# A change to a kernel

A Trainium2 kernel in raw Bass. Each change is traced through the code before it is run; then its result is given, and at the end why.

## The inputs

From the reference program:

~~~python
D_MODEL = 1024
BATCH = 1
SEQ = 512
DEPTH = 1
GDN_HEADS = 8
GDN_HEAD_DIM = 128
GDN_WIDTH = GDN_HEADS * GDN_HEAD_DIM
CONV_WIDTH = 4
GDN_CHUNK = 64
FOX_HEADS = 16
FOX_HEAD_DIM = 64
FOX_WIDTH = FOX_HEADS * FOX_HEAD_DIM
FOX_BLOCK = 128
D_FF = -(-8 * D_MODEL // (3 * 256)) * 256
EPS = 1e-6
IN_SPLITS = (
    GDN_WIDTH, GDN_WIDTH, GDN_WIDTH,
    GDN_WIDTH,
    GDN_HEADS, GDN_HEADS,
    FOX_WIDTH, FOX_WIDTH, FOX_WIDTH,
    FOX_HEADS,
    FOX_WIDTH,
    D_MODEL, D_MODEL,
)
D_IN = sum(IN_SPLITS)
kernel_name = "hybrid_gdn_fox_gated_merge"
_drawn_inputs = setup_inputs
def setup_inputs(seed: int = 0) -> dict:
    key = jax.random.key(seed)
    ks = jax.random.split(key, 20)
    f32 = jnp.float32
    def dense(k, fan_in, fan_out):
        return jax.random.normal(k, (DEPTH, fan_in, fan_out), f32) * fan_in ** -0.5
    def gain(k, n):
        return 1.0 + 0.02 * jax.random.normal(k, (DEPTH, n), f32)
    x = jax.random.normal(ks[0], (BATCH, SEQ, D_MODEL), f32)
    dt = jnp.exp(jax.random.uniform(ks[5], (DEPTH, GDN_HEADS), f32,
                                    minval=np.log(1e-3), maxval=np.log(1e-1)))
    return {
        "x": x,
        "norm_mix_w": gain(ks[1], D_MODEL),
        "w_in": dense(ks[2], D_MODEL, D_IN),
        "conv_w": jax.random.normal(ks[3], (DEPTH, CONV_WIDTH, 3 * GDN_WIDTH), f32) * CONV_WIDTH ** -0.5,
        "a_log": jnp.log(jax.random.uniform(ks[4], (DEPTH, GDN_HEADS), f32, minval=1.0, maxval=16.0)),
        "dt_bias": dt + jnp.log(-jnp.expm1(-dt)),
        "gdn_norm_w": gain(ks[6], GDN_HEAD_DIM),
        "fox_f_bias": jax.random.uniform(ks[7], (DEPTH, FOX_HEADS), f32, minval=1.0, maxval=4.0),
        "w_branch_a": dense(ks[8], GDN_WIDTH, D_MODEL),
        "w_branch_b": dense(ks[9], FOX_WIDTH, D_MODEL),
        "w_out": dense(ks[10], D_MODEL, D_MODEL),
        "norm_ffn_w": gain(ks[11], D_MODEL),
        "w_gate": dense(ks[12], D_MODEL, D_FF),
        "w_up": dense(ks[13], D_MODEL, D_FF),
        "w_down": dense(ks[14], D_FF, D_MODEL),
        "norm_final_w": 1.0 + 0.02 * jax.random.normal(ks[15], (D_MODEL,), f32),
    }
def setup_inputs(seed=0):
    import zlib
    import numpy as np
    out = dict(_drawn_inputs(seed))
    spreads = {}
    factors = {'norm_mix_w': 4.354, 'gdn_norm_w': 8.0, 'norm_ffn_w': 13.378, 'norm_final_w': 8.189}
    for name, (base, spread) in spreads.items():
        noise = np.random.default_rng([zlib.crc32(name.encode()), seed]).standard_normal(out[name].shape)
        drawn = base * np.exp(spread * noise) if base else spread * noise
        out[name] = __import__('jax').numpy.asarray(drawn.astype(out[name].dtype))
    for name, factor in factors.items():
        out[name] = (out[name] * factor).astype(out[name].dtype)
    return out
~~~

## The kernel

This version passes the check below. Parts that the changes do not touch are left out, as marked.

~~~python
from contextlib import ExitStack
import concourse.bass as bass
from concourse import mybir
ALU = mybir.AluOpType
ACT = mybir.ActivationFunctionType
AX = mybir.AxisListType
F32 = mybir.dt.float32
F32R = mybir.dt.float32r
BF16 = mybir.dt.bfloat16
P = 128
EPS = 1e-6
NEG = -1e30
def hybrid_block(nc, x, norm_mix_w, w_in, conv_w, a_log, dt_bias, gdn_norm_w, fox_f_bias, w_branch_a,
                 w_branch_b, w_out, norm_ffn_w, w_gate, w_up, w_down, norm_final_w, out):
    _, T, D = x.shape
    DK = gdn_norm_w.shape[1]
    H = a_log.shape[1]
    FH = fox_f_bias.shape[1]
# ... lines 19 to 21 left out
    C = P
    TT, KT, FT = T // P, D // P, F // P
# ... lines 24 to 45 left out
    FILLS = (6, 4, 35, 24, 5, 5, 4, 5, 4, 4, 4)
    LINE = 32
    BS = 16
    NB = P // BS
    with ExitStack() as ctx:
        def sem(name):
            return ctx.enter_context(nc.semaphore(name))
        def keep(name, shape, dt=F32):
            return ctx.enter_context(nc.sbuf_tensor(name, shape, dt))
        h_hi = keep("h_hi", [P, KT, T], F32R)
        h_lo = keep("h_lo", [P, KT, T], F32R)
        raw = keep("raw", [P, 4, UNIT])
        w_hi = keep("w_hi", [P, 2, UNIT], F32R)
        w_lo = keep("w_lo", [P, 2, UNIT], F32R)
        mixT = keep("mixT", [P, KT, T])
        ident = keep("ident", [P, P])
        step = keep("step", [P, 7 * P])
# ... lines 63 to 69 stand in the diff
        mask_b = keep("mask_b", [P, P], BF16)
        half_neg = keep("half_neg", [P, LINE])
        prm = keep("prm", [P, P])
        gate = keep("gate", [P, 2, T])
        tmp = keep("tmp", [P, 2, T])
        ss = keep("ss", [P, LINE])
        ms_half = keep("ms_half", [P, LINE])
        ms = keep("ms", [P, LINE])
        rstd = keep("rstd", [P, LINE])
        with ExitStack() as part:
            def sb(name, shape, dt=F32):
                return part.enter_context(nc.sbuf_tensor(name, shape, dt))
# ... lines 82 to 87 left out
        with ExitStack() as part:
            def sb(name, shape, dt=F32):
                return part.enter_context(nc.sbuf_tensor(name, shape, dt))
            pad_gdn = sb("pad_gdn", [P, LINE])
            qkv = sb("qkv", [P, NCONV, T])
# ... lines 93 to 100 stand in the diff
            Vb = sb("Vb", [P, H, C])
            qk = sb("qk", [P, H, C])
            qkT = sb("qkT", [P, H, C])
            S = sb("S", [P, H, DK])
            Lc = sb("Lc", [P, H, BS])
            Le = sb("Le", [P, H, BS])
            Wb = sb("Wb", [P, H, BS])
            Lq = sb("Lq", [P, H, 2 * BS])
            Em = sb("Em", [P, H, 2 * BS])
            prod = sb("prod", [P, H, BS])
            ofn = sb("ofn", [P, H, C])
            gv = sb("gv", [P, TT, 3 * H])
            gabs = sb("gabs", [P, TT, 3 * H])
            sp = sb("sp", [P, TT, 3 * H])
# ... lines 115 to 121 stand in the diff
            cum = sb("cum", [FH, T])
            ksum = sb("ksum", [P, 2 * H])
            nsum = sb("nsum", [P, 2 * H])
            rn = sb("rn", [P, 2 * H])
            bn = sb("bn", [P, H])
            bn2 = sb("bn2", [P, H])
            c1 = sb("c1", [P, H])
# ... lines 129 to 135 stand in the diff
        with ExitStack() as part:
            def sb(name, shape, dt=F32):
                return part.enter_context(nc.sbuf_tensor(name, shape, dt))
# ... lines 139 to 146 left out
            with ExitStack() as exact:
                probs = exact.enter_context(nc.sbuf_tensor("probs", [P, 2 * NS], F32))
# ... lines 149 to 160 left out
        with ExitStack() as part:
            def sb(name, shape, dt=F32):
                return part.enter_context(nc.sbuf_tensor(name, shape, dt))
# ... lines 164 to 167 left out
        with ExitStack() as part:
            def sb(name, shape, dt=F32):
                return part.enter_context(nc.sbuf_tensor(name, shape, dt))
# ... lines 171 to 178 left out
        ps = ctx.enter_context(nc.psum_tensor("ps", [P, 8, 512], F32))
# ... lines 180 to 186 left out
        consts_ready = sem("consts_ready")
# ... lines 188 to 202 left out
        gate_step = sem("gate_step")
        gate_sums = sem("gate_sums")
        gexp_ready = sem("gexp_ready")
        cum_taken = sem("cum_taken")
        cum_stored = sem("cum_stored")
        conv_seed = sem("conv_seed")
# ... lines 209 to 215 stand in the diff
        norm_sum = sem("norm_sum")
        k_sums = sem("k_sums")
        q_sums = sem("q_sums")
# ... lines 219 to 231 left out
        gm_ready = sem("gm_ready")
        D_done = sem("D_done")
# ... lines 234 to 238 left out
        Kd_ready = sem("Kd_ready")
        Vb_ready = sem("Vb_ready")
        G_done = sem("G_done")
        qk_done = sem("qk_done")
        L_ready = sem("L_ready")
        qk_ready = sem("qk_ready")
        Z_ready = sem("Z_ready")
        qk_turned = sem("qk_turned")
        qkT_ready = sem("qkT_ready")
        Y_done = sem("Y_done")
        Y_ready = sem("Y_ready")
        Zd_done = sem("Zd_done")
        Zd_added = sem("Zd_added")
        T_turned = sem("T_turned")
        T_ready = sem("T_ready")
        ks_done = sem("ks_done")
        qs_done = sem("qs_done")
        X_ready = sem("X_ready")
        qs_ready = sem("qs_ready")
        w_done = sem("w_done")
        w_ready = sem("w_ready")
        qkw_done = sem("qkw_done")
        S_done = sem("S_done")
        o_ready = sem("o_ready")
        S_ready = sem("S_ready")
# ... lines 264 to 333 left out
        def led(s, n):
            return n + LEAD[s]
        block = ctx.enter_context(nc.Block())
        def heads(t):
            return t.unsqueeze(2).broadcast_to([P, t.shape[1], C])
        def half(t, q):
            return t[:, 4 * q:4 * q + 4, :]
        def half_Y(q):
            return Yn[:, 4 * q:4 * q + 4, 0:C // 2]
        def banks(b, n=1):
            return ps[:, b:b + n, :]
        def half_bank(b):
            return ps[:, b, 0:256].rearrange("p (h c) -> p h c", h=4)
        def odd(t, n):
# ... lines 348 to 353 stand in the diff
            return ps[:, b, :].rearrange("p (h c) -> p h c", h=4)
        ROW_AT = {}
        for bank, some in ((4, (1, 2, 3, 4, 5, 6, 7, 8, 10)), (5, (9, 11, 12, 13, 14)), (0, (15,))):
# ... lines 357 to 361 left out
        QUADS = [slice(q, q + 2 * BS) for q in range(0, P, 2 * BS)]
# ... lines 363 to 446 left out
        def _(pool):
            pool.memset(ident[:, :], 0.0).then_inc(consts_ready, 1)
            pool.memset(step[:, :], 1.0).then_inc(consts_ready, 1)
# ... lines 450 to 456 stand in the diff
            pool.memset(wsm[:, :, 32:P], 0.0).then_inc(wsm_zero, 1)
            pool.memset(own_neg[:, 0:NB], -1.0).then_inc(consts_ready, 1)
            pool.wait_ge(consts_ready, 10)
            def select(t, pattern, base, cm, op, fill):
                return pool.affine_select(out=t, in_=t, compare_op=op, fill=fill, base=base, pattern=pattern,
                                          channel_multiplier=cm)
            select(ident[:, :], [[-1, P]], 0, 1, ALU.not_equal, 1.0).then_inc(consts_ready, 1)
            def power(dst, src, n):
                return pool.tensor_tensor(dst, src, half_neg[:, 0:n], ALU.pow)
            def low_part(q, r):
                pool.wait_ge(w_high, 4 * q + r + 1)
                pool.tensor_tensor(w_lo[:, r % 2, :], raw[:, r, :], w_hi[:, r % 2, :], ALU.subtract)\
# ... lines 469 to 478 left out
            select(step[:, :], [[1, 7 * P]], -3 * P, -1, ALU.is_ge, 0.0).then_inc(consts_ready, 1)
            select(after[:, :], [[-1, P]], 0, 1, ALU.is_gt, 0.0).then_inc(consts_ready, 1)
            select(low[:, :], [[-1, P]], 0, 1, ALU.is_ge, 0.0).then_inc(consts_ready, 1)
            tri = tri_neg[:, :].rearrange("p (b j) -> p b j", j=BS)
            select(tri, [[-BS, NB], [-1, BS]], 0, 1, ALU.is_gt, 0.0).then_inc(consts_ready, 1)
            pool.wait_ge(consts_ready, 15)
            select(tri, [[BS, NB], [0, BS]], BS - 1, -1, ALU.is_ge, 0.0).then_inc(consts_ready, 1)
            row_power(2)
            row_power(3)
# ... lines 488 to 501 stand in the diff
            units(QKV0 + 1, NCONV // 4 - 1)
            low_part(GATE0, 0)
            low_part(GATE0, 1)
            def ahead(c, u):
# ... lines 506 to 519 stand in the diff
                pool.wait_ge(k_sums, c + 1)
                power(rn[:, H:2 * H], nsum[:, H:2 * H], H).then_inc(rk_ready, 1)
                pool.wait_ge(E_masked, c + 1)
                pool.wait_ge(row_step, c * 3 + 2)
                pool.tensor_tensor(Eb[:, :, :], E[:, :, :], heads(bn2[:, :]), ALU.mult).then_inc(Eb_ready, 1)
# ... lines 525 to 570 left out
        def _(act):
            def high_part(q, r, first=False):
# ... lines 573 to 575 left out
                act.activation(w_hi[:, r % 2, :], raw[:, r, :], ACT.Copy).then_inc(w_high, 1)
# ... lines 577 to 618 left out
            act.wait_ge(gate_sums, 2)
            act.activation(cum[:, :], ps[0:FH, 6, :], ACT.Copy).then_inc(cum_taken, 1)
# ... lines 621 to 625 left out
            act.wait_ge(gate_sums, 2)
# ... lines 627 to 629 left out
            def decay(c):
                act.wait_ge(D_done, c * 2 + 2)
# ... lines 632 to 638 left out
            def fill_done(c, u):
                q, r = GATE0 + (c * FILL + u) // 4, (c * FILL + u) % 4
                high_ahead(q, r)
                act.wait_ge(unit_done, 4 * q + r + 1)
                s = gate_stored[u % 2]
                act.wait_ge(s, led(s, c * (16 * FILL // 2) + 16 * (u // 2)))
                act.activation(gate[:, u % 2, :], ps[:, 6 + u % 2, :], ACT.Copy if u >= 2 else ACT.Silu)\
                    .then_inc(fill_taken, 1)
                act.wait_ge(fill_taken, led(fill_taken, c * FILL + u + 1))
                act.dma_start(gate_dram[u // 2, c * 2 + u % 2], gate[:, u % 2, :]).then_inc(s, 16)
            def chunk(c):
                if c > 0:
                    o_out(c - 1)
                for a in range(2):
                    act.wait_ge(k_turned, c * 2 + a + 1)
                    act.activation(half(Tm, a), bank4(a), ACT.Square).then_inc(k_squared, 1)
                for a in range(2):
                    act.wait_ge(q_turned, c * 2 + a + 1)
                    act.activation(half(qk, a), bank4(2 + a), ACT.Square).then_inc(q_squared, 1)
                if c > 0:
                    fill_done(c - 1, 5)
                fill_done(c, 0)
                for a in range(2):
                    act.wait_ge(qk_turned, c * 2 + a + 1)
                    act.activation(half(qkT, a), bank4(2 + a), ACT.Copy).then_inc(qkT_ready, 1)
                fill_done(c, 1)
                act.wait_ge(W_done, c + 1)
# ... lines 666 to 677 stand in the diff
                        .then_inc(T_ready, 1)
                for a in range(2):
                    act.wait_ge(Y_done, c * 6 + 4 + a + 1)
                    act.activation(half_Y(a)[0:64], half_bank(2 + a)[0:64], ACT.Copy, scale=-1.0)\
                        .then_inc(Y_ready, 1)
                for a in range(2):
                    act.wait_ge(Zd_done, c * 6 + 4 + a + 1)
# ... lines 685 to 692 stand in the diff
                    act.wait_ge(w_done, led(w_done, c * 2 + a + 1))
                    act.activation(half(w, a), bank4(2 + a), ACT.Copy).then_inc(w_ready, 1)
                act.wait_ge(o_ready, led(o_ready, c * 2 + 2))
# ... lines 696 to 698 left out
                fill_done(c, 4)
                if c == TT - 1:
                    fill_done(c, 5)
# ... lines 702 to 705 left out
            def fox(i, products, attention):
# ... lines 707 to 718 left out
                if products:
# ... lines 720 to 723 left out
                    act.activation(vT[:, :], ps[:, 0, :], ACT.Copy).then_inc(v_taken, 1)
# ... lines 725 to 731 left out
                if products:
# ... lines 733 to 739 left out
                    for h in range(2):
                        for v in range(2):
                            act.activation(k2[v * FD:(v + 1) * FD, h, :], ps[h * FD:(h + 1) * FD, 2, :],
                                           ACT.Copy).then_inc(k_taken, 1)
# ... lines 744 to 817 left out
        def _(dve):
            def copy(dst, src):
                return dve.tensor_copy(dst, src)
# ... lines 821 to 849 left out
            copy(wsm_hi[:, :, :], wsm[:, :, :]).then_inc(wsm_high, 1)
            dve.wait_ge(consts_ready, 11)
# ... lines 852 to 856 left out
            def conv(q, r):
                dve.wait_ge(conv_seed, q * 4 + r + 1)
                for n in range(1, TAPS):
                    if n > 1:
                        dve.wait_ge(conv_tap, q * 12 + 3 * r + n - 1)
                    dve.scalar_tensor_tensor(
                        out=cv[:, r % 2, n:T], in0=ps[:, r, 0:T - n],
                        scalar=prm[:, bass.ds(q * 4 + ((TAPS - 1 - n) * NCONV + r), 1)],
                        in1=cv[:, r % 2, n:T], op0=ALU.mult, op1=ALU.add).then_inc(conv_tap, 1)
# ... lines 866 to 870 left out
            for r in range(4):
                conv(1, r)
                if r == 0:
                    dve.wait_ge(small_back, 1)
                    dve.tensor_tensor(gv[:, :, 0:H], small[:, :, 0:H],
                                      bias_dt[:, :].unsqueeze(1).broadcast_to([P, TT, H]), ALU.add)\
                        .then_inc(small_taken, 1)
                    dve.scalar_tensor_tensor(out=gv[:, :, H:3 * H], in0=small[:, :, 2 * H:32], scalar=-1.0,
                                             in1=bias_ff[:, :].unsqueeze(1).broadcast_to([P, TT, FH]),
                                             op0=ALU.mult, op1=ALU.subtract).then_inc(small_taken, 1)
                    copy(gb[:, :, :], small[:, :, H:2 * H]).then_inc(small_taken, 1)
                if r == 2:
                    dve.wait_ge(gate_exp, 5)
                    dve.scalar_tensor_tensor(out=sp[:, :, :], in0=gv[:, :, :], scalar=0.0, in1=gabs[:, :, :],
                                             op0=ALU.max, op1=ALU.add).then_inc(gate_step, 1)
                    dve.tensor_scalar(gb[:, :, :], gb[:, :, :], 1.0, None, ALU.add).then_inc(gate_step, 1)
                    dve.wait_ge(gate_step, 2)
                    dve.reciprocal(beta[:, :].rearrange("p (t h) -> p t h", t=TT), gb[:, :, :])\
                        .then_inc(gate_step, 1)
                    dve.scalar_tensor_tensor(out=g[:, :].rearrange("p (t h) -> p t h", t=TT),
# ... lines 891 to 902 stand in the diff
            dve.wait_ge(gexp_ready, 1)
            dve.wait_ge(conv_out, NCONV)
            def decay_cut(c):
                dve.wait_ge(E_exp, c + 1)
                for q in QUADS:
                    dve.tensor_tensor(Em[q, :, :], E[q, :, q], tri32[q].unsqueeze(1).broadcast_to([2 * BS, H, 2 * BS]),
                                      ALU.mult).then_inc(E_cut, 1)
            def wide(t, shape):
                return t.unsqueeze(1).broadcast_to(shape)
            STEPS = 2 * (BS - 1)
            def chunk(c):
# ... lines 914 to 922 stand in the diff
                dve.wait_ge(q_squared, c * 2 + 2)
                dve.tensor_reduce(ksum[:, 0:H], qk[:, :, :], AX.X, ALU.add).then_inc(norm_sum, 1)
                dve.wait_ge(norm_sum, c * 2 + 2)
                dve.tensor_scalar(nsum[:, 0:H], ksum[:, 0:H], EPS, None, ALU.add).then_inc(q_sums, 1)
                dve.tensor_scalar(Wb[:, :, :], wide(eye[:, 0:BS], [P, H, BS]), -1.0, None, ALU.mult)\
# ... lines 928 to 933 left out
                dve.scalar_tensor_tensor(out=c1[:, :], in0=bn2[:, :], scalar=-1.0, in1=gexp[:, 0, hc],
# ... lines 935 to 938 left out
                for a in range(2):
                    dve.wait_ge(v_turned, c * 2 + a + 1)
                    dve.tensor_tensor(half(Vb, a), bank4(4 + a), heads(bn[:, 4 * a:4 * a + 4]), ALU.mult)\
                        .then_inc(Vb_ready, 1)
# ... lines 943 to 948 left out
                for a in range(2):
                    dve.tensor_tensor(half(L, a), bank4(2 + a), half(Eb, a), ALU.mult).then_inc(L_ready, 1)
                dve.wait_ge(Lq_ready, c * 4 + 4)
                dve.tensor_tensor(Lc[:, :, :], Lq[:, :, 0:BS], Lq[:, :, BS:2 * BS], ALU.add).then_inc(Lc_step, 1)
# ... lines 953 to 956 left out
                for a in range(2):
                    dve.wait_ge(qk_done, c * 2 + a + 1)
                    dve.tensor_tensor(half(qk, a), bank4(a), half(E, a), ALU.mult).then_inc(qk_ready, 1)
                dve.wait_ge(Lc_step, c * 2 + 2)
                dve.wait_ge(Vb_ready, c * 2 + 2)
                def spread(row):
                    dve.stream_shuffle(ROW_AT[row], Le[:, :, 0:row + 1],
                                       [lane // BS * BS + row for lane in range(2 * BS)]).then_inc(rows_made, 1)
# ... lines 965 to 967 left out
                for row in range(1, BS):
                    at = step0 + 2 * (row - 1)
                    dve.wait_ge(rows_made, c * (BS - 1) + row)
                    dve.wait_ge(fs_step, at)
                    dve.tensor_tensor(prod[:, :, 0:row + 1], ROW_AT[row], Wb[:, :, 0:row + 1], ALU.mult)\
                        .then_inc(fs_step, 1)
                    if row + 2 < BS:
                        spread(row + 2)
                    dve.wait_ge(fs_step, at + 1)
                    dve.tensor_reduce(Wb[:, :, row:row + 1].rearrange("p h o -> p (h o)"), prod[:, :, 0:row + 1],
                                      AX.X, ALU.add).then_inc(fs_step, 1)
                dve.wait_ge(fs_step, step0 + STEPS)
                dve.sem_inc(W_done, 1)
# ... lines 981 to 1010 stand in the diff
                                             in1=bank4(4 + h // 4)[:, h % 4, :], op0=ALU.mult,
                                             op1=ALU.add).then_inc(S_ready, 1)
                dve.wait_ge(rq_ready, c + 1)
                dve.wait_ge(o_squared, c + 1)
                dve.tensor_reduce(oss[:, :], ofn[:, :, :], AX.X, ALU.add).then_inc(o_summed, 1)
# ... lines 1016 to 1020 left out
                dve.tensor_scalar(oss[:, :], oss[:, :], 1.0 / (DK * DK), EPS, ALU.mult, ALU.add)\
# ... lines 1022 to 1026 left out
                dve.wait_ge(o_ready, led(o_ready, c * 2 + 2))
                dve.tensor_tensor(ofn[:, :, :], o[:, :, :], heads(osc[:, :]), ALU.mult).then_inc(of_ready, 1)
# ... lines 1029 to 1033 left out
            def fox(i, products, attention):
                if attention:
# ... lines 1036 to 1057 left out
                    dve.tensor_scalar(efo, efo, 1.0, None, ALU.add).then_inc(fo_step, 1)
                    dve.wait_ge(fo_step, 2 * i - 1)
                    dve.reciprocal(efo, efo).then_inc(fo_step, 1)
                if products:
                    dve.wait_ge(q_taken, 2 * i + 2)
                    for h in range(2):
                        dve.scalar_tensor_tensor(out=q2[FD:P, h, :], in0=ps[h * FD:(h + 1) * FD, 1, :],
                                                 scalar=FD ** -0.5, in1=q2[0:FD, h, :].bitcast(F32),
                                                 op0=ALU.mult, op1=ALU.subtract).then_inc(q_ready, 1)
# ... lines 1067 to 1174 left out
        def _(pe):
            def turn(dst, src):
                return pe.transpose(dst, src, ident[:src.shape[0], :src.shape[0]])
            def turn_rows():
                for t in range(TT):
                    pe.wait_ge(x_scaled, t + 1)
                    for k in range(KT):
                        if (t, k) == (0, KT - 1):
                            pe.wait_ge(prm_ready, 1)
                        last = turn(ps[:, k, t * P:(t + 1) * P], xn[:, t, k * P:(k + 1) * P])
                        if t == TT - 1:
                            last.then_inc(x_turned, 1)
# ... lines 1187 to 1193 left out
            def unit(q, r, hi, lo, tasks=(), last_input=None, at=None):
# ... lines 1195 to 1197 left out
                for n in range(len(PASSES)):
# ... lines 1199 to 1202 left out
                    last = product(r, slot(r), (hi, lo), n)
                last.then_inc(unit_done, 1)
                for task in tasks:
                    task()
            pe.wait_ge(consts_ready, 11)
            pe.wait_ge(prm_loaded, 64)
            turn(ps[:, 7, 0:NPRM], prm_rows[0:NPRM, :]).then_inc(prm_turned, 1)
# ... lines 1210 to 1213 left out
            def first_conv(r, lag):
# ... lines 1215 to 1219 left out
                for at, n in enumerate(order):
# ... lines 1221 to 1225 left out
                    last = pe.matmul(ps[:, r, :], slot(r)[wl][k], (h_hi, h_lo)[xl][:, k, :], start=(at == 0),
                                     stop=(at == len(order) - 1))
                last.then_inc(unit_done, 1)
# ... lines 1229 to 1234 left out
            for n in range(len(PASSES)):
                last = product(4, small_w, (h_hi, h_lo), n)
            last.then_inc(small_unit, 1)
            for r in range(4):
                conv(1, r)
                if r == 0:
                    pe.wait_ge(small_copied, 1)
# ... lines 1242 to 1248 stand in the diff
            last.then_inc(gate_sums, 1)
            for t in range(TT):
                last = pe.matmul(ps[0:FH, 6, :], sp[:, t, H:3 * H], step[:, (3 - t) * P:(3 - t) * P + T],
                                 start=(t == 0), stop=(t == TT - 1))
            last.then_inc(gate_sums, 1)
            with pe.Fori(2, NCONV // 4) as i:
                for r in range(4):
                    conv(i, r)
            pe.wait_ge(cum_taken, 1)
# ... lines 1258 to 1267 stand in the diff
                def qT(n):
                    return qkv[:, n, cols]
                def kT(n):
                    return qkv[:, H + n, cols]
                def vT_(n):
                    return qkv[:, 2 * H + n, cols]
                def fill(m):
                    for _ in range(m):
                        u, n = divmod(at[0], len(PASSES))
                        nn = c * FILL + u
                        q, r = GATE0 + nn // 4, nn % 4
                        if n == 0:
                            pe.wait_ge(w_low, 4 * q + r + 1)
                            pe.wait_ge(fill_taken, led(fill_taken, c * FILL + u - 1))
                        last = product(6 + u % 2, slot(r), (h_hi, h_lo), n)
                        if n == len(PASSES) - 1:
                            last.then_inc(unit_done, 1)
                        at[0] += 1
                def per_head(a, do, sem_):
                    for h in range(4):
                        last = do(h, 4 * a + h)
                    last.then_inc(sem_, 1)
# ... lines 1290 to 1292 left out
                for a in range(2):
                    per_head(a, lambda h, n: turn(bank4(a)[:, h, :], kT(n)), k_turned)
                pe.wait_ge(S_ready, led(S_ready, c * 8))
                for a in range(2):
                    per_head(a, lambda h, n: turn(bank4(4 + a)[:, h, :], vT_(n)), v_turned)
                pe.wait_ge(oT_ready, led(oT_ready, c * 2))
                for a in range(2):
                    per_head(a, lambda h, n: turn(bank4(2 + a)[:, h, :], qT(n)), q_turned)
                fill(FILLS[0])
                pe.wait_ge(q_squared, c * 2 + 2)
                for a in range(2):
# ... lines 1304 to 1310 stand in the diff
                pe.wait_ge(L_ready, c * 2 + 2)
                for a in range(2):
                    pe.wait_ge(qk_ready, c * 2 + a + 1)
                    per_head(a, lambda h, n: turn(bank4(2 + a)[:, h, :], qk[:, n, :]), qk_turned)
                fill(FILLS[3])
                pe.wait_ge(Z_left, c * (NB // 2) + NB // 2)
# ... lines 1317 to 1341 stand in the diff
                fill(FILLS[6])
                for a in range(2):
                    pe.wait_ge(T_ready, c * 6 + 4 + a + 1)
                    pe.wait_ge(Y_ready, c * 6 + 4 + a + 1)
# ... lines 1346 to 1366 stand in the diff
                    pe.wait_ge(o_ready, led(o_ready, c * 2 + 2))
                    decay(c + 1)
                fill(FILL * len(PASSES) - at[0])
            def o_turns(c):
                pe.wait_ge(of_ready, led(of_ready, c + 1))
                for a in range(2):
                    for h in range(4):
                        last = turn(bank4(2 + a)[:, h, :], ofn[:, 4 * a + h, :])
                    last.then_inc(of_turned, 1)
# ... lines 1376 to 1381 left out
            def fox(i, products, attention):
# ... lines 1383 to 1400 left out
                def probs_turn(h):
                    def go():
# ... lines 1403 to 1407 left out
                        for bank, parts in TURNED:
                            for k, col in parts:
                                for b in range(k, TT):
                                    s = START[h * TT + b] + k * P
                                    last = turn(ps[:, bank, col + (b - k) * P:col + (b - k + 1) * P], probs[:, s:s + P])
                            last.then_inc(probs_turned, 1)
                    return go
                def values(h):
                    def go():
# ... lines 1417 to 1419 left out
                        for k in range(TT):
                            s, n = h * NS + KSTART[k], (TT - k) * P
                            for at, half_p in enumerate((pT_hi, pT_lo)):
                                last = pe.matmul(ps[:, 7 - h, k * P:T], v2[:, k, h, :], half_p[:, s:s + n],
# ... lines 1424 to 1426 left out
                def v_turn():
                    pe.wait_ge(v_taken, i + 1)
                    for b in range(TT):
                        last = turn(ps[:, 5, b * P:(b + 1) * P], vT[:, b * P:(b + 1) * P])
# ... lines 1431 to 1473 left out
            def x2_turn(j):
                def go():
# ... lines 1476 to 1478 left out
                    for t in range(TT):
                        last = turn(ps[:, 4 + t, j % 4 * P:(j % 4 + 1) * P], x2T[:, j, t * P:(t + 1) * P])
# ... lines 1481 to 1507 left out
            def down(k):
# ... lines 1509 to 1515 left out
                for at, (t, n, p) in enumerate(order):
# ... lines 1517 to 1519 left out
                    last = pe.matmul(ps[:, 2 * t + n, :], xt[:, k, t * P:(t + 1) * P],
# ... lines 1521 to 1554 left out
~~~

## The check

Each version is built for the chip and then run in the instruction-level simulator with its race detector on. The run must end, and the outputs must be finite and agree with the reference within bounds. A version can fail by a data race, a semaphore race, a deadlock, NaN or inf, wrong values, a read of memory that it has not written, or a refusal by the build. The simulator fills memory that was never written with NaN and refuses most reads of bytes that still belong to an earlier tile.

## Change 1, to the kernel above

~~~diff
--- before.py
+++ after.py
@@ -63,7 +63,7 @@
         after = keep("after", [P, P])
         low = keep("low", [P, P])
         tri_neg = keep("tri_neg", [P, P])
-        blk_neg = keep("blk_neg", [P, 2, P // 2])
+        blk_neg = keep("blk_neg", [P, P // 2])
         eye = keep("eye", [P, LINE])
         own_neg = keep("own_neg", [P, 5 * LINE])
         ident_b = keep("ident_b", [P, P], BF16)
@@ -93,8 +93,11 @@
             o = sb("o", [P, H, C])
             Tm = sb("Tm", [P, H, C])
             Zm = sb("Zm", [P, H, C])
-            gm = sb("gm", [P, H, C])
-            E = sb("E", [P, H, C])
+            with ExitStack() as masks:
+                Eb = masks.enter_context(nc.sbuf_tensor("Eb", [P, H, C], F32))
+                E = masks.enter_context(nc.sbuf_tensor("E", [P, H, C], F32))
+            gm_hi = sb("gm_hi", [P, H, C], F32R)
+            gm_lo = sb("gm_lo", [P, H, C], F32R)
             L = sb("L", [P, H, C])
             Yn = sb("Yn", [P, H, C])
             Kd = sb("Kd", [P, H, C])
@@ -115,7 +118,10 @@
             gb = sb("gb", [P, TT, H])
             beta = sb("beta", [P, TT * H])
             g = sb("g", [P, TT * H])
+            g_hi = sb("g_hi", [P, TT * H], F32R)
+            g_lo = sb("g_lo", [P, TT * H], F32R)
             gexp = sb("gexp", [P, 3, TT * H])
+            upto = sb("upto", [P, P], F32R)
             bias_dt = sb("bias_dt", [P, H])
             bias_ff = sb("bias_ff", [P, FH])
             alog = sb("alog", [P, H])
@@ -129,7 +135,6 @@
             oss = sb("oss", [P, H])
             osc = sb("osc", [P, H])
             cv = tmp
-            Eb = gm
             X = Yn
             w = Tm
             smT = Kd[0:32, 0:4, :].rearrange("p a n -> p (a n)")
@@ -209,7 +214,7 @@
         conv_tap = sem("conv_tap")
         conv_bank = sem("conv_bank")
         conv_out = sem("conv_out")
-        state_zero = sem("state_zero")
+        g_split = sem("g_split")
         q_turned = sem("q_turned")
         k_squared = sem("k_squared")
         q_squared = sem("q_squared")
@@ -348,6 +353,8 @@
             if len(t.shape) == 3:
                 return t.rearrange("p h (r two s) -> p h r two s", two=2, s=2 << n)[:, :, :, 1, :]
             return t.rearrange("p (r two s) -> p r two s", two=2, s=2 << n)[:, :, 1, :]
+        PAIRS = [(slice(r, r + 2 * BS), slice(r + 2 * BS, r + 4 * BS), slice(r // 2, r // 2 + 2 * BS))
+                 for r in (0, P // 2)]
         def odd_like(t, n):
             return t.rearrange("p (r s) -> p r s", s=2 << n)
         def bank4(b):
@@ -450,7 +457,7 @@
             pool.memset(after[:, :], 1.0).then_inc(consts_ready, 1)
             pool.memset(low[:, :], 1.0).then_inc(consts_ready, 1)
             pool.memset(tri_neg[:, :], -1.0).then_inc(consts_ready, 1)
-            pool.memset(blk_neg[:, :, :], -1.0).then_inc(consts_ready, 1)
+            pool.memset(blk_neg[:, :], -1.0).then_inc(consts_ready, 1)
             pool.memset(ident_b[:, :], 0.0).then_inc(consts_ready, 1)
             pool.memset(mask_b[:, :], 0.0).then_inc(consts_ready, 1)
             pool.memset(half_neg[:, :], -0.5).then_inc(consts_ready, 1)
@@ -488,14 +495,12 @@
             low_part(QKV0, 0)
             select(ident_b[:, :], [[-1, P]], 0, 1, ALU.not_equal, 1.0).then_inc(consts_ready, 1)
             select(mask_b[:, :], [[-1, P]], 0, 1, ALU.is_ge, NEG).then_inc(consts_ready, 1)
-            for n in range(2):
-                s = BS << n
-                v = blk_neg[:, n, :].rearrange("p (r s) -> p r s", s=s)
-                select(v, [[-2 * s, P // (2 * s)], [0, s]], 0, 1, ALU.is_ge, 0.0).then_inc(consts_ready, 1)
-                pool.wait_ge(consts_ready, 19 + 2 * n)
-                select(v, [[2 * s, P // (2 * s)], [0, s]], s - 1, -1, ALU.is_ge, 0.0).then_inc(consts_ready, 1)
+            v = blk_neg[:, :].rearrange("p (r s) -> p r s", s=BS)
+            select(v, [[-2 * BS, P // (2 * BS)], [0, BS]], 0, 1, ALU.is_ge, 0.0).then_inc(consts_ready, 1)
+            pool.wait_ge(consts_ready, 19)
+            select(v, [[2 * BS, P // (2 * BS)], [0, BS]], BS - 1, -1, ALU.is_ge, 0.0).then_inc(consts_ready, 1)
             select(own_neg[:, 0:NB], [[-BS, NB]], 0, 1, ALU.is_ge, 0.0).then_inc(consts_ready, 1)
-            pool.wait_ge(consts_ready, 23)
+            pool.wait_ge(consts_ready, 21)
             select(own_neg[:, 0:NB], [[BS, NB]], BS - 1, -1, ALU.is_ge, 0.0).then_inc(consts_ready, 1)
             for r in range(1, 4):
                 low_part(QKV0, r)
@@ -506,14 +511,17 @@
                 n = c * FILL + u + 2
                 low_part(GATE0 + n // 4, n % 4)
             def decay_rows(c):
-                pool.wait_ge(L_ready, 2 * c)
-                pool.tensor_tensor(gm[:, :, :], after[:, :].unsqueeze(1).broadcast_to([P, H, C]),
-                                   heads(g[:, c * H:c * H + H]), ALU.mult).then_inc(gm_ready, 1)
+                if c > 0:
+                    pool.wait_ge(L_ready, 2 * c)
+                    pool.wait_ge(qk_ready, 2 * c)
+                for rows, half_g in ((gm_hi, g_hi), (gm_lo, g_lo)):
+                    pool.tensor_tensor(rows[:, :, :], after[:, :].unsqueeze(1).broadcast_to([P, H, C]),
+                                       heads(half_g[:, c * H:c * H + H].bitcast(F32)), ALU.mult).then_inc(gm_ready, 1)
             def decay_mask(c):
                 pool.wait_ge(E_cut, 4 * c + 4)
                 pool.tensor_tensor(E[:, :, :], E[:, :, :], low[:, :].unsqueeze(1).broadcast_to([P, H, C]),
                                    ALU.mult).then_inc(E_masked, 1)
-            pool.wait_ge(gate_sums, 2)
+            pool.wait_ge(g_split, 3)
             decay_rows(0)
             decay_mask(0)
             for c in range(TT):
@@ -666,12 +674,14 @@
                 for b in range(NB // 2, NB):
                     act.activation(Zm[:, :, b * BS:(b + 1) * BS], Wb[:, :, :], ACT.Copy,
                                    scale=own_neg[:, b:b + 1]).then_inc(Z_right, 1)
-                for n in range(2):
-                    for a in range(2):
-                        act.wait_ge(T_turned, c * 6 + 2 * n + a + 1)
-                        act.activation(half(Tm, a), bank4(4 + a), ACT.Copy).then_inc(T_ready, 1)
-                    if n == 0:
-                        fill_done(c, 2)
+                for a in range(2):
+                    act.wait_ge(T_turned, c * 6 + a + 1)
+                    act.activation(half(Tm, a), bank4(4 + a), ACT.Copy).then_inc(T_ready, 1)
+                fill_done(c, 2)
+                for a in range(2):
+                    act.wait_ge(T_turned, c * 6 + 2 + a + 1)
+                    act.activation(half(Tm, a)[0:2 * BS, :, 0:C // 2], bank4(4 + a)[0:2 * BS, :, 0:C // 2], ACT.Copy)\
+                        .then_inc(T_ready, 1)
                 for a in range(2):
                     act.wait_ge(T_turned, c * 6 + 4 + a + 1)
                     act.activation(half(Tm, a)[0:64, :, 0:64], bank4(4 + a)[0:64, :, 0:64], ACT.Copy)\
@@ -685,8 +695,8 @@
                     act.activation(half(Zm, a)[0:64, :, 64:P], half_bank(4 + a)[0:64], ACT.Copy)\
                         .then_inc(Z_ready, 1)
                 fill_done(c, 3)
-                for h in range(H):
-                    act.wait_ge(qs_done, c * 2 + h // 4 + 1)
+                for h in range(H if c > 0 else 0):
+                    act.wait_ge(qs_done, c * 2 - 2 + h // 4 + 1)
                     act.activation(o[:, h, :], bank4(4 + h // 4)[:, h % 4, :], ACT.Copy,
                                    scale=gexp[:, 0, c * H + h:c * H + h + 1]).then_inc(qs_ready, 1)
                 for a in range(2):
@@ -891,12 +901,17 @@
                                              in0=sp[:, :, 0:H], scalar=-1.0,
                                              in1=alog[:, :].unsqueeze(1).broadcast_to([P, TT, H]),
                                              op0=ALU.mult, op1=ALU.mult).then_inc(gate_step, 1)
+                    dve.wait_ge(gate_step, 4)
+                    copy(g_hi[:, :], g[:, :]).then_inc(g_split, 1)
+                    dve.wait_ge(g_split, 1)
+                    dve.tensor_tensor(g_lo[:, :], g[:, :], g_hi[:, :].bitcast(F32), ALU.subtract)\
+                        .then_inc(g_split, 1)
+                    dve.wait_ge(consts_ready, 22)
+                    copy(upto[:, :], step[:, 3 * P:4 * P]).then_inc(g_split, 1)
             with dve.Fori(2, NCONV // 4) as i:
                 for r in range(4):
                     conv(i, r)
-            dve.memset(S[:, :, :], 0.0).then_inc(state_zero, 1)
-            dve.wait_ge(state_zero, 1)
-            dve.wait_ge(consts_ready, 24)
+            dve.wait_ge(consts_ready, 22)
             dve.tensor_reduce(tri32, tri_neg[:, :].rearrange("p (q j) -> p j q", q=4), AX.X, ALU.add)\
                 .then_inc(eye_ready, 1)
             dve.wait_ge(eye_ready, 2)
@@ -914,9 +929,10 @@
                 hc = slice(c * H, c * H + H)
                 for a in range(2):
                     dve.wait_ge(k_squared, c * 2 + a + 1)
-                    dve.tensor_tensor(half(Kd, a), bank4(a),
-                                      heads(gexp[:, 1, c * H + 4 * a:c * H + 4 * a + 4]), ALU.mult)\
-                        .then_inc(Kd_ready, 1)
+                    if c < TT - 1:
+                        dve.tensor_tensor(half(Kd, a), bank4(a),
+                                          heads(gexp[:, 1, c * H + 4 * a:c * H + 4 * a + 4]), ALU.mult)\
+                            .then_inc(Kd_ready, 1)
                 dve.tensor_reduce(ksum[:, H:2 * H], Tm[:, :, :], AX.X, ALU.add).then_inc(norm_sum, 1)
                 dve.wait_ge(norm_sum, c * 2 + 1)
                 dve.tensor_scalar(nsum[:, H:2 * H], ksum[:, H:2 * H], EPS, None, ALU.add).then_inc(k_sums, 1)
@@ -981,30 +997,42 @@
                 for b in range(NB // 2):
                     dve.tensor_scalar(Zm[:, :, b * BS:(b + 1) * BS], Wb[:, :, :], own_neg[:, b:b + 1], None, ALU.mult)\
                         .then_inc(Z_left, 1)
-                for n in range(2):
-                    v = n + 3
-                    for a in range(2):
-                        dve.wait_ge(Y_done, c * 6 + 2 * n + a + 1)
-                        dve.tensor_tensor(half_Y(a), half_bank(2 + a), blk_neg[:, n:n + 1, :]
-                                          .broadcast_to([P, 4, C // 2]), ALU.mult).then_inc(Y_ready, 1)
-                    for a in range(2):
-                        dve.wait_ge(Zd_done, c * 6 + 2 * n + a + 1)
-                        z = odd(half(Zm, a), v)
-                        dve.tensor_tensor(z, z, half_bank(a).rearrange("p h (r s) -> p h r s", s=2 << v),
-                                          ALU.add).then_inc(Zd_added, 1)
+                for a in range(2):
+                    dve.wait_ge(Y_done, c * 6 + a + 1)
+                    dve.tensor_tensor(half_Y(a), half_bank(2 + a), wide(blk_neg[:, :], [P, 4, C // 2]), ALU.mult)\
+                        .then_inc(Y_ready, 1)
+                for a in range(2):
+                    dve.wait_ge(Zd_done, c * 6 + a + 1)
+                    z = odd(half(Zm, a), 3)
+                    dve.tensor_tensor(z, z, half_bank(a).rearrange("p h (r s) -> p h r s", s=2 * BS),
+                                      ALU.add).then_inc(Zd_added, 1)
+                for a in range(2):
+                    dve.wait_ge(Y_done, c * 6 + 2 + a + 1)
+                    dve.tensor_scalar(half_Y(a)[0:2 * BS], half_bank(2 + a)[0:2 * BS], -1.0, None, ALU.mult)\
+                        .then_inc(Y_ready, 1)
+                for a in range(2):
+                    dve.wait_ge(Zd_done, c * 6 + 2 + a + 1)
+                    for left, right, at in PAIRS:
+                        copy(half(Zm, a)[left, :, right], half_bank(a)[0:2 * BS, :, at]).then_inc(Zd_added, 1)
                 dve.wait_ge(Vb_ready, c * 2 + 2)
                 dve.wait_ge(row_step, c * 3 + 3)
                 dve.wait_ge(Zd_done, c * 6 + 6)
-                for h in range(H):
-                    dve.wait_ge(ks_done, c * 2 + h // 4 + 1)
+                for h in range(H if c > 0 else 0):
+                    dve.wait_ge(ks_done, c * 2 - 2 + h // 4 + 1)
                     dve.scalar_tensor_tensor(out=X[:, h, :], in0=bank4(h // 4)[:, h % 4, :],
                                              scalar=c1[:, h:h + 1], in1=Vb[:, h, :], op0=ALU.mult,
                                              op1=ALU.add).then_inc(X_ready, 1)
                 for a in range(2):
                     dve.wait_ge(qkw_done, c * 2 + a + 1)
-                    dve.wait_ge(qs_ready, c * 8 + 4 * a + 4)
+                    if c == 0:
+                        copy(half(o, a), bank4(a)).then_inc(o_ready, 1)
+                        continue
+                    dve.wait_ge(qs_ready, c * 8 - 8 + 4 * a + 4)
                     dve.tensor_tensor(half(o, a), half(o, a), bank4(a), ALU.add).then_inc(o_ready, 1)
-                for h in range(H):
+                for a in range(2 if c == 0 else 0):
+                    dve.wait_ge(S_done, a + 1)
+                    copy(half(S, a), bank4(4 + a)).then_inc(S_ready, 4)
+                for h in range(H if 0 < c < TT - 1 else 0):
                     dve.wait_ge(S_done, c * 2 + h // 4 + 1)
                     dve.scalar_tensor_tensor(out=S[:, h, :], in0=S[:, h, :],
                                              scalar=gexp[:, 2, c * H + h:c * H + h + 1],
@@ -1242,7 +1270,7 @@
                     for t in range(TT):
                         last = turn(ps[:, 5, t * 32:(t + 1) * 32], smT[:, t * P:(t + 1) * P])
                     last.then_inc(small_back, 1)
-            pe.wait_ge(consts_ready, 24)
+            pe.wait_ge(consts_ready, 22)
             pe.wait_ge(gate_step, 4)
             for n, lhs in enumerate((step[:, 3 * P:4 * P], after[:, :], step[:, 4 * P:5 * P])):
                 last = pe.matmul(ps[:, 5, n * TT * H:(n + 1) * TT * H], lhs, g[:, :], start=True, stop=True)
@@ -1258,10 +1286,12 @@
             def mm(dst, lhs, rhs):
                 return pe.matmul(dst, lhs, rhs, start=True, stop=True)
             def decay(c):
-                pe.wait_ge(gm_ready, c + 1)
-                for a in range(2):
-                    mm(ps[:, a, :], step[:, 3 * P:4 * P], half(gm, a).rearrange("p h c -> p (h c)"))\
-                        .then_inc(D_done, 1)
+                pe.wait_ge(gm_ready, 2 * c + 2)
+                for a in range(2):
+                    for rows in (gm_hi, gm_lo):
+                        last = pe.matmul(ps[:, a, :], upto[:, :], half(rows, a).rearrange("p h c -> p (h c)"),
+                                         start=(rows is gm_hi), stop=(rows is gm_lo))
+                    last.then_inc(D_done, 1)
             def chunk(c):
                 cols = slice(c * C, c * C + C)
                 at = [0]
@@ -1304,7 +1334,8 @@
                     per_head(a, lambda h, n: mm(bank4(2 + a)[:, h, :], kT(n), kT(n)), G_done)
                 fill(FILLS[1])
                 pe.wait_ge(k_squared, c * 2 + 2)
-                pe.wait_ge(Kd_ready, c * 2 + 2)
+                if c < TT - 1:
+                    pe.wait_ge(Kd_ready, c * 2 + 2)
                 for a in range(2):
                     per_head(a, lambda h, n: mm(bank4(a)[:, h, :], qT(n), kT(n)), qk_done)
                 fill(FILLS[2])
@@ -1317,25 +1348,37 @@
                 pe.wait_ge(Z_right, c * (NB // 2) + NB // 2)
                 for a in range(2):
                     per_head(a, lambda h, n: turn(bank4(4 + a)[:, h, :], Zm[:, n, :]), T_turned)
-                for n in range(2):
-                    v = n + 3
-                    for a in range(2):
-                        if n == 0:
-                            pe.wait_ge(qkT_ready, c * 2 + a + 1)
-                        per_head(a, lambda h, m: mm(odd_like(half_bank(2 + a)[:, h, :], v), L[:, m, :],
-                                                    odd(Zm[:, m, :], v)), Y_done)
-                    fill(FILLS[4])
-                    for a in range(2):
-                        pe.wait_ge(Y_ready, c * 6 + 2 * n + a + 1)
-                        pe.wait_ge(T_ready, c * 6 + 2 * n + a + 1)
-                        per_head(a, lambda h, m: mm(half_bank(a)[:, h, :], Tm[:, m, :], Yn[:, m, 0:C // 2]), Zd_done)
-                    fill(FILLS[5])
-                    for a in range(2):
-                        pe.wait_ge(Zd_added, c * 4 + 2 * n + a + 1)
-                        if n == 0:
-                            per_head(a, lambda h, m: turn(bank4(4 + a)[:, h, :], Zm[:, m, :]), T_turned)
-                        else:
-                            per_head(a, lambda h, m: turn(bank4(4 + a)[0:64, h, 0:64], Zm[0:64, m, 0:64]), T_turned)
+                for a in range(2):
+                    pe.wait_ge(qkT_ready, c * 2 + a + 1)
+                    per_head(a, lambda h, m: mm(odd_like(half_bank(2 + a)[:, h, :], 3), L[:, m, :], odd(Zm[:, m, :], 3)),
+                             Y_done)
+                fill(FILLS[4])
+                for a in range(2):
+                    pe.wait_ge(Y_ready, c * 6 + a + 1)
+                    pe.wait_ge(T_ready, c * 6 + a + 1)
+                    per_head(a, lambda h, m: mm(half_bank(a)[:, h, :], Tm[:, m, :], Yn[:, m, 0:C // 2]), Zd_done)
+                fill(FILLS[5])
+                def pairs(do):
+                    for left, right, at in PAIRS:
+                        last = do(left, right, at)
+                    return last
+                for a in range(2):
+                    pe.wait_ge(Zd_added, c * 6 + a + 1)
+                    per_head(a, lambda h, m: pairs(lambda left, right, at: pe.transpose(
+                        bank4(4 + a)[0:2 * BS, h, at], Zm[left, m, left], ident[left, left])), T_turned)
+                for a in range(2):
+                    per_head(a, lambda h, m: pairs(lambda left, right, at: mm(
+                        half_bank(2 + a)[0:2 * BS, h, at], L[right, m, left], Zm[right, m, right])), Y_done)
+                fill(FILLS[4])
+                for a in range(2):
+                    pe.wait_ge(Y_ready, c * 6 + 2 + a + 1)
+                    pe.wait_ge(T_ready, c * 6 + 2 + a + 1)
+                    per_head(a, lambda h, m: pairs(lambda left, right, at: mm(
+                        half_bank(a)[0:2 * BS, h, at], Tm[0:2 * BS, m, at], Yn[0:2 * BS, m, at])), Zd_done)
+                fill(FILLS[5])
+                for a in range(2):
+                    pe.wait_ge(Zd_added, c * 6 + 2 + 2 * a + 2)
+                    per_head(a, lambda h, m: turn(bank4(4 + a)[0:64, h, 0:64], Zm[0:64, m, 0:64]), T_turned)
                 for a in range(2):
                     per_head(a, lambda h, n: mm(half_bank(2 + a)[0:64, h, :], L[64:P, n, 0:64], Zm[64:P, n, 64:P]),
                              Y_done)
@@ -1346,21 +1389,28 @@
                     per_head(a, lambda h, n: mm(half_bank(4 + a)[0:64, h, :], Tm[0:64, n, 0:64],
                                                 Yn[0:64, n, 0:C // 2]), Zd_done)
                 fill(FILLS[7])
-                for a in range(2):
-                    per_head(a, lambda h, n: mm(bank4(a)[:, h, :], kT(n), S[:, n, :]), ks_done)
+                if c > 0:
+                    for a in range(2):
+                        per_head(a, lambda h, n: mm(bank4(a)[:, h, :], kT(n), S[:, n, :]), ks_done)
                 pe.wait_ge(Z_ready, c * 2 + 2)
-                for a in range(2):
-                    per_head(a, lambda h, n: mm(bank4(4 + a)[:, h, :], qT(n), S[:, n, :]), qs_done)
+                if c > 0:
+                    for a in range(2):
+                        per_head(a, lambda h, n: mm(bank4(4 + a)[:, h, :], qT(n), S[:, n, :]), qs_done)
                 fill(FILLS[8])
                 for a in range(2):
-                    pe.wait_ge(X_ready, led(X_ready, c * 8 + 4 * a + 4))
-                    per_head(a, lambda h, n: mm(bank4(2 + a)[:, h, :], Zm[:, n, :], X[:, n, :]), w_done)
+                    if c > 0:
+                        pe.wait_ge(X_ready, led(X_ready, c * 8 - 8 + 4 * a + 4))
+                    else:
+                        pe.wait_ge(Vb_ready, 2)
+                    rhs = X if c > 0 else Vb
+                    per_head(a, lambda h, n: mm(bank4(2 + a)[:, h, :], Zm[:, n, :], rhs[:, n, :]), w_done)
                 fill(FILLS[9])
                 for a in range(2):
                     pe.wait_ge(w_ready, c * 2 + a + 1)
                     per_head(a, lambda h, n: mm(bank4(a)[:, h, :], qkT[:, n, :], w[:, n, :]), qkw_done)
-                for a in range(2):
-                    pe.wait_ge(qs_ready, c * 8 + 4 * a + 4)
+                for a in range(2 if c < TT - 1 else 0):
+                    if c > 0:
+                        pe.wait_ge(qs_ready, c * 8 - 8 + 4 * a + 4)
                     per_head(a, lambda h, n: mm(bank4(4 + a)[:, h, :], Kd[:, n, :], w[:, n, :]), S_done)
                 fill(FILLS[10])
                 if c < TT - 1:
~~~

### Trace

1. The hunks in order.
- `blk_neg` becomes [P, 64].
- `Eb` and `E` are allocated in an inner stack `masks` that closes before `gm_hi` and `gm_lo` (F32R), so the pairs can share bytes.
- `g_hi`, `g_lo` and `upto` are new. `Eb = gm` goes, and `state_zero` becomes `g_split`.
- `PAIRS` is new: (0:32, 32:64, 0:32) and (64:96, 96:128, 32:64).
- Pool: two fewer `consts_ready` increments. `decay_rows` writes two halves. Its first wait is `g_split` 3.
- ACT: level 2 copies only `Tm[0:32, :, 0:64]`. `qs` is skipped at c=0.
- DVE: `g` is split, the S memset is gone, Kd is skipped in the last chunk, levels 1 and 2 are written out, and c=0 copies replace the updates of `o` and `S`.
- PE: `decay` is a hi/lo accumulation. Level 2 uses 32-row operands in banks 0 to 5. State products are skipped at c=0, and S products in the last chunk.

2. Constant counts. Ten memsets give 10 and ident 11; step, after, low and the first tri give 15; the second tri gives 16, `ident_b` 17 and `mask_b` 18. The blk selects give 19, a wait for 19, then 20. The own selects give 21, a wait for 21, then 22. The PE and DVE waits for 22 can be met, and every printed wait of 24 is changed. Any in omitted lines cannot be judged.

3. Split of g. `gate_step` reaches 4 with the write of `g`, and DVE waits for 4. The `g_hi` copy makes `g_split` 1, which is waited for; `g_lo` makes 2 and `upto` makes 3. Pool waits for 3. `step[:, 3P:4P]` is 1 where column ≥ row, and its writer is covered by the wait for 22. Pool reaches 22 before any work on `low_part(QKV0, 1)`, so it does not need this DVE block. Closed by `pool.wait_ge(g_split, 3)`.

4. Can overlaid `gm` and `E` bytes clash? PE `decay(c)` waits for `gm_ready` 2c+2, both halves. ACT waits for `D_done` c*2+2, counted on the last matmul of each group, before writing E. For c+1, Pool waits for `L_ready` 2(c+1), the last reads of Eb, and for `qk_ready` 2(c+1), the last DVE reads of E. The Em reads are covered by `E_cut`. For c=0, `g_split` 3 follows DVE work fed by PE after the x transposes. Closed by the two waits in `decay_rows`. `qk_ready` needs `qk_done`, which PE issues after 10 fill passes. The omitted Pool order decides whether `Lq_ready` interferes.

5. Decay accumulation. Each bank gets hi with start and lo with stop, nothing between them. Both operands are F32R, N is 512, one bank. The values are a product by 0 or 1, so the split holds. Closed.

6. Level 1 on DVE. `odd(half(Zm, a), 3)` uses `s=2 << 3` = 16, so 128 = 4 × 2 × 16 and z is [128, 4, 4, 16]. The old second operand used `s=2 << v`, also 16, giving [128, 4, 4, 16]. The new one is `half_bank(a).rearrange("p h (r s) -> p h r s", s=2 * BS)`. BS is 16, so s=32 and 64 = 2 × 32, giving [128, 4, 2, 32]. Is that an equal shape? No: dimensions (4, 16) meet (2, 32) in one `tensor_tensor`, and neither broadcasts to the other. The flat order of 256 elements per partition is the same, so a builder that compares only counts would give the right sums. Every other printed elementwise call shapes its operands alike, for instance `beta[:, :].rearrange("p (t h) -> p t h", t=TT)` against `gb[:, :, :]`. The Trainium skill does not say whether a builder compares shapes. This remains a real finding, on every schedule and before any run.

7. Level 1 mask. `blk_neg` as 4 blocks of 16 is 64 columns, and `wide(blk_neg[:, :], [P, 4, C // 2])` matches `half_Y(a)`. Closed.

8. Level 2 algebra. Y = L[right, left]ᵀ Zm[right, right] lands in [0:32, at]; DVE negates it. Tm[0:32, at] is Zm[left, left] transposed, so Zd = Zm[left, left] times the negated Y, copied to Zm[left, right]. It has the form of the last level with 64 rows. Both 32-column parts of each Tm and Y bank are written before the [0:32, 0:64] reads. Values hold.

9. Counts of level 2. `T_turned`, `Y_done` and `Zd_done` stay at 6 per chunk. `Zd_added` gets 2 and then 2 × 2, so 6. The PE waits are c*6+1, c*6+2, then c*6+4 and c*6+6. For c=0 these are 1, 2, 4, 6; for c=3 they are 19, 20, 22, 24. The last wait precedes the 64-row Y products. Bank 4+a is reused after `T_ready`, bank 2+a after `Y_ready`, bank a after `Zd_added`. Closed.

10. Row tiles. Level 2 Y matmuls read L and Zm from partition 32 and then 96 and write the same bank 2+a, partitions 0:32, with no wait between. The transposes read from 0 and 64 and write bank 4+a likewise. The PSUM page of the Trainium skill says that two TensorE writes from different row tiles of one tiling mode into one bank × quadrant raise a collision at 4 or more columns, and software must keep them apart. Here there are 32 columns. So this is a hazard on the chip, a possible class B if the simulator models concurrent row tiles. PE program order may be all that its detector considers.

11. Chunk 0. `Vb` stands for X under `pe.wait_ge(Vb_ready, 2)`. `o` is copied from banks 0 and 1 after `qkw_done`. S is copied from banks 4 and 5 after `S_done`, with `S_ready` raised 4 each, total 8. Chunk 1 waits for `led(S_ready, 8)` before reusing banks 4 and 5 and before reading S. `S_done` writes banks 4 and 5 after `Z_ready` 2, ACT's last read there. The removed memset has no remaining reader at c=0. Closed.

12. Later chunks. At c=1, `qs_done` and `ks_done` are waited as 1 and 2, `qs_ready` as 4 and 8, `X_ready` as 4 and 8 past its lead. At c=3 they are 5 and 6, then 20 and 24. Kd and S of the last chunk have no reader. The LEAD table is left out.

13. Weighing. The mismatched views of step 6 are met first, at build, if shapes are compared; a flat count would let them through. The row tiles of step 10 come second. The rest of the rewrite holds. The forecast is a refusal of the `Zd_added` addition with [4, 4, 16] against [4, 2, 32], with a pass left possible if only element counts matter.

Verdict before the run: the build refuses it (chance of passing: 37 in 100).

### Result

The version failed with a data race.

~~~text
PsumBankConflict: PSUM bank conflict (core 0): PE WRITE(ps) and the earlier PE WRITE(ps) both use PSUM bank 4, partitions 0-31, and nothing orders them: the earlier instruction is PE instruction #800 and engine PE is only synchronized with PE instructions through #790. PSUM collision: two Tensor Engine matmuls from different row tiles (stationary operands at SBUF partitions 0 and 64, tiling mode 32x128) write the same PSUM bank quadrant (partitions 0-31 and 0-31) without ordering. The PE array runs different row tiles of one tiling mode concurrently; on trn2 this is NRT error 1004 (PSUM_COLLISION) at 4 or more fp32 columns per matmul and silently wrong sums at 1-2 columns.
Prior Instruction I-4100 :  PE Matmult wait:S[Zd_added]>=1 out=[dt.float32@ps_set+2048:[[4096, 32], [1, 32]]] in=[dt.float32@ident_set:[[128, 32], [1, 32]], dt.float32@Zm_set:[[1024, 32], [1, 32]]] start_tensor_calc=True stop_tensor_calc=True is_transpose=True tile_size=(32, 32) tile_position=(0, 0) 
Current Instruction I-4101 :  PE Matmult out=[dt.float32@ps_set+2080:[[4096, 32], [1, 32]]] in=[dt.float32@ident_set+8256:[[128, 32], [1, 32]], dt.float32@Zm_set+65600:[[1024, 32], [1, 32]]] start_tensor_calc=True stop_tensor_calc=True is_transpose=True tile_size=(32, 32) tile_position=(64, 0) 
~~~

## Trying a fix

Step 10 found it: instructions I-4100 and I-4101 are the `PAIRS` transposes of `Zm[left, m, left]`, tile positions (64, 0) against (0, 0), in bank 4. The `Y_done` pairs repeat it from partitions 32 and 96. Full-height operands give every write one row tile; off-block rows of `Zm` are zero.

~~~diff
--- before.py
+++ after.py
@@ -1365,9 +1365,9 @@
                 for a in range(2):
                     pe.wait_ge(Zd_added, c * 6 + a + 1)
-                    per_head(a, lambda h, m: pairs(lambda left, right, at: pe.transpose(
-                        bank4(4 + a)[0:2 * BS, h, at], Zm[left, m, left], ident[left, left])), T_turned)
-                for a in range(2):
                     per_head(a, lambda h, m: pairs(lambda left, right, at: mm(
-                        half_bank(2 + a)[0:2 * BS, h, at], L[right, m, left], Zm[right, m, right])), Y_done)
+                        bank4(4 + a)[0:2 * BS, h, at], Zm[:, m, left], ident[:, left])), T_turned)
+                for a in range(2):
+                    per_head(a, lambda h, m: pairs(lambda left, right, at: mm(
+                        half_bank(2 + a)[0:2 * BS, h, at], L[:, m, left], Zm[:, m, right])), Y_done)
                 fill(FILLS[4])
                 for a in range(2):
~~~

Both products now contract over 128 partitions, so no two row tiles meet in a bank. `ident[:, left]` picks the transposed diagonal block, and zeros of `Zm` outside `right` drop the extra rows of `L`. The `Zd_done` pairs already share partition 0. Counts and banks stay. `Zm` is written in full and its readers precede the level 2 copies. The risk is a later fault in chunk 0 or in left-out waits and LEAD values. Chance of passing: 80 in 100.

The patched version passed the check.

The run confirms that the collision is gone and the values stay within bounds; the patched version was not run on a chip. The patch cures the fault and adds no wait. It gives up the 32-row operands of the level 2 transposes and Y products; the `Zd_done` products keep theirs. A bank for each row tile would be another repair. The edits to the transposes and to the Y products were not tested apart.

## Why change 1 failed

The rule is on the PSUM page of the Trainium skill and in the message: TensorE writes from different row tiles of one tiling mode into one bank and quadrant must be ordered. PE's queue order does not do that.

The earlier kernel used full 128-row operands in this level, hence no second row tile.

A chip would be harmed: the page gives error 1004 at 4 or more columns for this case. This kernel on a chip was not run.

The trace in hindsight. Step 10 found the transposes and the Y products, but closed with "PE program order may be all that its detector considers". That was assumed. The page it cited says software must order such writes, and the printed loop has no wait between the two calls of `do`. 32 columns is well past the 4-column threshold, and the missing order stands in the printed code on every schedule.

Step 6 gave the lead to [4, 4, 16] against [4, 2, 32]. It had itself noted that the flat order agrees, and named no rule that refuses the pair. The build accepted it: the failing version ran in the simulator, and the patched version keeps `s=2 * BS` and passed. It is no fault.

Step 13 then ranked a guess about the builder above a stated hardware rule.

To carry over. When full-height matmuls or transposes are cut into shorter operands in different row tiles, list start partition, PSUM bank and output quadrant of each; writes from two row tiles of one tiling mode into one bank and quadrant can collide unless something other than the issue order orders them.
